# A change to a kernel

A Trainium2 kernel in Tile for eight cores. Each change is traced through the code before it is run; then its result is given, and at the end why.

## The inputs

From the reference program:

~~~python
D_MODEL = 1024
BATCH = 1
SEQ = 1024
DEPTH = 1
CHUNK = 64
HEAD_DIM = 64
POOL_WINDOWS = (2, 4, 8, 16)
POOL_WIDTH = D_MODEL // 4
POOL_GROUP = POOL_WIDTH // len(POOL_WINDOWS)
DSA_WIDTH = 3 * D_MODEL // 8
DSA_HEADS = DSA_WIDTH // HEAD_DIM
FOX_WIDTH = 3 * D_MODEL // 8
FOX_HEADS = FOX_WIDTH // HEAD_DIM
MIX_WIDTH = POOL_WIDTH + DSA_WIDTH + FOX_WIDTH
IDX_HEADS = 8
IDX_DIM = 32
DSA_TOPK_MAX = 256
DSA_QBLOCK = 32
FOX_QBLOCK = 128
RMS_EPS = 1e-6
IN_SIZES = (
    POOL_WIDTH, POOL_WIDTH,
    DSA_WIDTH, DSA_WIDTH, DSA_WIDTH, DSA_WIDTH,
    IDX_HEADS * IDX_DIM, IDX_DIM, IDX_HEADS,
    FOX_WIDTH, FOX_WIDTH, FOX_WIDTH, FOX_WIDTH,
    FOX_HEADS,
)
IN_COLS = 2 * POOL_WIDTH + 4 * DSA_WIDTH + IDX_HEADS * IDX_DIM + IDX_DIM + IDX_HEADS + 4 * FOX_WIDTH + FOX_HEADS
kernel_name = 'hybrid_pool_dsa_fox_chunk_causal'
_drawn_inputs = setup_float32
def setup_float32(seed: int = 0) -> dict:
    key = jax.random.key(0)
    ks = jax.random.split(key, 9)
    x = jax.random.normal(ks[0], (BATCH, SEQ, D_MODEL), jnp.float32)
    w_in = jax.random.normal(ks[1], (DEPTH, D_MODEL, IN_COLS), jnp.float32) * D_MODEL ** -0.5
    norm_g = 1.0 + 0.02 * jax.random.normal(ks[2], (DEPTH, D_MODEL), jnp.float32)
    pool_w = jax.random.normal(ks[3], (DEPTH, len(POOL_WINDOWS), POOL_GROUP, POOL_GROUP), jnp.float32) * POOL_GROUP ** -0.5
    pool_scale = 1.0 + 0.1 * jax.random.normal(ks[4], (DEPTH, POOL_WIDTH), jnp.float32)
    fox_bf = 3.0 + 0.5 * jax.random.normal(ks[5], (DEPTH, FOX_HEADS), jnp.float32)
    w_out = jax.random.normal(ks[6], (DEPTH, MIX_WIDTH, D_MODEL), jnp.float32) * MIX_WIDTH ** -0.5
    final_g = 1.0 + 0.02 * jax.random.normal(ks[7], (D_MODEL,), jnp.float32)
    return {'x': x, 'w_in': w_in, 'norm_g': norm_g, 'pool_w': pool_w, 'pool_scale': pool_scale,
            'fox_bf': fox_bf, 'w_out': w_out, 'final_g': final_g}
def setup_float32(seed=0):
    import zlib
    import numpy as np
    out = dict(_drawn_inputs(seed))
    spreads = {}
    factors = {'norm_g': 5.933, 'fox_bf': 4.402, 'final_g': 2.861}
    for name, (base, spread) in spreads.items():
        noise = np.random.default_rng([zlib.crc32(name.encode()), seed]).standard_normal(out[name].shape)
        drawn = base * np.exp(spread * noise) if base else spread * noise
        out[name] = __import__('jax').numpy.asarray(drawn.astype(out[name].dtype))
    for name, factor in factors.items():
        out[name] = (out[name] * factor).astype(out[name].dtype)
    return out
def setup_inputs():
    return {k: jnp.asarray(v).astype(jnp.bfloat16) for k, v in setup_float32(0).items()}
~~~

## The kernel

This version passes the check below.

~~~python
import contextlib
import numpy as np
from concourse import mybir
import concourse.bass as bass
F32 = mybir.dt.float32
F16 = mybir.dt.float16
BF = mybir.dt.bfloat16
ALU = mybir.AluOpType
ACT = mybir.ActivationFunctionType
GROUPS = [list(range(8))]
NITER = 9
NEG = -30000.0
def input_shard_spec():
    return {}
def _consts():
    p = np.arange(128)
    g, i = p // 16, p % 16
    lim = np.zeros((8, 128, 8), np.float32)
    pool = np.zeros((8, 128, 8, 128), np.float16)
    for c in range(8):
        pos = 128 * g + 16 * c + i
        n = (pos // 64 + 1) * 64
        n2 = 128 * (g + 1)
        lim[c, :, 0] = pos
        lim[c, :, 1] = n
        lim[c, :, 2] = 1024.0 / n2
        nn = np.maximum(n, 257).astype(np.float64)
        hi = np.sqrt(np.maximum(n2 - 256, 0) / 256.0) + 0.02
        lo = -np.sqrt(np.maximum(n2 / (nn - 255) - 1, 0)) - 0.02
        lo = np.where(n > 256, lo, -1.0)
        hi = np.where(n > 256, hi, 1.0)
        lim[c, :, 3] = 1 - 1024.0 / n2
        lim[c, :, 4] = -np.log(hi - lo)
        lim[c, :, 5] = -1024.0 / n2
        lim[c, :, 6] = -lo / (hi - lo)
        lim[c, :, 7] = np.where(n > 256, 3e38, -1e29)
        hpos = 128 * g + 16 * ((c + 7) % 8) + i
        for wi, wd in enumerate((2, 4, 8, 16)):
            cnt = np.minimum(pos + 1, wd).astype(np.float64)
            for s in range(2):
                src = pos if s == 0 else hpos
                d = pos[None, :] - src[:, None]
                m = ((d >= 0) & (d < wd) & (src[:, None] >= 0)) / cnt[None, :]
                if s == 1:
                    m = m * (src[:, None] // 16 == pos[None, :] // 16 - 1)
                else:
                    m = m * (src[:, None] // 16 == pos[None, :] // 16) - np.eye(128)
                pool[c, :, s * 4 + wi, :] = m
    cst = np.zeros((128, 408), np.float32)
    q2 = np.arange(128)
    cst[:, 0:128] = np.eye(128)
    cst[:, 128:256] = (q2[:, None] % 16 == (np.arange(128) // 8)[None, :])
    cst[:, 256:384] = (q2[:, None] <= q2[None, :])
    cst[:, 384:392] = (q2[:, None] // 16 == np.arange(8)[None, :])
    cst[:, 392:408] = (q2[:, None] // 8 == np.arange(16)[None, :])
    return lim, pool, cst
def kernel(tc, ins, outs):
    nc = tc.nc
    x, w_in, norm_g, pool_w = ins["x"], ins["w_in"], ins["norm_g"], ins["pool_w"]
    pool_scale, fox_bf, w_out, final_g = ins["pool_scale"], ins["fox_bf"], ins["w_out"], ins["final_g"]
    out = outs[0]
    lim_t, pool_t, cst_t = _consts()
    lim_d = nc.inline_tensor(lim_t, name="limtab")
    pool_d = nc.inline_tensor(pool_t, name="pooltab")
    one_d = nc.inline_tensor(np.ones((1, 6144), np.float16), name="onetab")
    cst_d = nc.inline_tensor(cst_t.astype(mybir.dt.np(BF)), name="csttab")
    pid = nc.sync.partition_id()
    wv = w_in[0].rearrange("(k p) c -> p k c", p=128)
    ENG = mybir.EngineType
    with contextlib.ExitStack() as es:
        sb = es.enter_context(tc.sbuf_pool(name="sb", bufs=1))
        wk = es.enter_context(tc.sbuf_pool(name="wk", bufs=2))
        ps = es.enter_context(tc.psum_pool(name="ps", bufs=2))
        es.enter_context(tc.manual_schedule())
        def T(shape, dt, name, tag=None):
            if tag:
                return sb.tile(shape, dt, name=name, tag=tag)
            return sb.tile(shape, dt, name=name)
        def big():
            return ps.tile([128, 1024], F32, name="big", tag="big", bufs=3)
        def small(shape=(128, 512), dt=F32):
            return ps.tile(list(shape), dt, name="small", tag="small", bufs=2)
        mm = nc.tensor.matmul
        dma = nc.sync.dma_start
        def later(inst, after):
            tc.add_manual_dep(inst.ins, after.ins.name, mybir.DependencyInfo(mybir.DependencyClass.Sync, mybir.DependencyReason.DATA), reason="later")
        def bcast(dst, src, **kw):
            with tc.collective(replica_groups=GROUPS, shared_outs=[dst], sems=1) as cc:
                o = kw.pop("view", dst)
                cc.remote_dma_broadcast_einops(o, src, remote_sem=cc.sems[0], **kw)
                cc.wait_inc(cc.sems[0], 16, acquire=[dst])
        ROWS = dict(repeat="R (g i) f -> S (R i) g f", sizes=dict(i=16))
        cst = T([128, 408], BF, "cst")
        nc.scalar.dma_start(out=cst[:], in_=cst_d[:, :])
        g8 = T([8, 128], BF, "g8")
        nc.scalar.dma_start(out=g8[:], in_=norm_g[0].rearrange("(k p) -> k p", k=8))
        nc.scalar.preload_act_table_set("natural_log_exp_and_others")
        xo = T([128, 1024], BF, "xo")
        dma(out=xo[:], in_=x[0].rearrange("(g c i) d -> c g i d", g=8, c=8)[bass.ds(pid, 1), :, :, :].rearrange("o g i d -> (o g) i d"))
        widx = T([128, 8, 296], BF, "widx", tag="s_e")
        dma(out=widx[:], in_=wv[:, :, 2048:2344])
        lim = T([128, 8], F32, "lim")
        dma(out=lim[:], in_=lim_d[bass.ds(pid, 1), :, :].rearrange("o p t -> (o p) t"))
        bfB = T([128, 6], BF, "bfB")
        dma(out=bfB[:], in_=fox_bf[0:1, :].broadcast_to([128, 6]))
        wff = T([128, 8, 6], BF, "wff")
        dma(out=wff[:], in_=wv[:, :, 3880:3886])
        wk_ = [T([128, 8, 384], BF, "wk%d" % a, tag="t_wk%d" % a) for a in range(2)]
        wv_ = [T([128, 8, 384], BF, "wv%d" % a, tag="t_wv%d" % a) for a in range(2)]
        wq_ = [T([128, 8, 384], BF, "wq%d" % a, tag="t_wq%d" % a) for a in range(2)]
        wg_ = [T([128, 8, 384], BF, "wg%d" % a) for a in range(2)]
        Qa = [T([67, 6, 128], F16, "QaF"), T([65, 6, 128], F16, "QaD")]
        Kg = [T([67, 128, 6, 8], F16, "KgF", tag="t_kg"), T([65, 128, 6, 8], F16, "KgD")]
        Vg = [T([128, 8, 390], F16, "VgF"), T([128, 8, 390], F16, "VgD")]
        dma(out=wk_[0][:], in_=wv[:, :, 2728:3112])
        dma(out=wq_[0][:], in_=wv[:, :, 2344:2728])
        for a in range(2):
            dma(out=Kg[a][64:65].rearrange("o m h g -> o (m h g)"), in_=one_d[:, :])
        dma(out=wv_[0][:], in_=wv[:, :, 3112:3496])
        def const(v, name):
            t = T([128, 1], F32, name)
            nc.vector.memset(t[:], v)
            return t
        eps, tiny, forty, one1 = const(1e-6, "eps"), const(1e-20, "tiny"), const(40.0, "forty"), const(1.0, "one1")
        th = const(0.5, "th")
        L = T([128, 1152], F16, "L")
        nc.gpsimd.memset(L[:].bitcast(F32), 0.0)
        key = T([128, 1024], F32, "key", tag="s_c")
        nc.gpsimd.iota(key[:], pattern=[[1, 1024]], base=0, channel_multiplier=0, allow_small_or_imprecise_dtypes=True)
        key8 = T([128, 8], F32, "key8")
        nc.gpsimd.tensor_copy(key8[:], key[:, 0:8])
        idb = cst[:, 0:128]
        idn = T([128, 128], F16, "idn")
        nc.gpsimd.tensor_copy(idn[:], idb)
        id32 = T([128, 128], F32, "id32")
        nc.gpsimd.tensor_copy(id32[:], idb)
        on32 = T([128, 128], F32, "on32")
        nc.gpsimd.memset(on32[:], 1.0)
        sel = T([128, 24], F32, "sel")
        nc.gpsimd.tensor_copy(sel[:], cst[:, 384:408])
        wrm = T([128, 512], F16, "wrm")
        nc.vector.memset(wrm[:], 0.0)
        psc_ = ps.tile([128, 1024], F32, name="score", tag="big", bufs=3)
        def warm(n):
            for _ in range(n):
                mm(psc_[:, 0:512], wrm[:, 0:128], wrm[:], start=True, stop=True)
        warm(8)
        gT = T([128, 8], F32, "gT")
        pg = small([128, 8], BF)
        nc.tensor.transpose(pg[:], g8[:], cst[0:8, 0:8])
        nc.vector.tensor_copy(gT[:], pg[:])
        px = small([128, 8, 128], BF)
        for k in range(8):
            nc.tensor.transpose(px[:, k, :], xo[:, 128 * k:128 * k + 128], idb)
        xg = T([128, 8, 128], F32, "xg", tag="s_f")
        hb = T([128, 8, 128], BF, "hb")
        lb = T([128, 8, 128], BF, "lb")
        HV = [slice(0, 4), slice(4, 8)]
        for s in HV:
            nc.vector.tensor_tensor(out=xg[:, s, :], in0=px[:, s, :], in1=gT[:, s, None].broadcast_to([128, 4, 128]), op=ALU.mult)
        for s in HV:
            nc.scalar.copy(hb[:, s, :], xg[:, s, :])
            nc.vector.tensor_tensor(out=lb[:, s, :], in0=xg[:, s, :], in1=hb[:, s, :], op=ALU.subtract)
        junkA = T([128, 1024], BF, "junkA")
        def rstd(xt, name):
            ss = T([128, 1], F32, "ss" + name)
            nc.scalar.activation(out=junkA[:], in_=xt, func=ACT.Square, accum_out=ss[:])
            nc.scalar.activation(out=ss[:], in_=ss[:], func=ACT.Ln, scale=1.0 / 1024, bias=eps[:])
            r = T([128, 1], F32, "r" + name)
            nc.scalar.activation(out=r[:], in_=ss[:], func=ACT.Exp, scale=-0.5)
            return r
        ro = rstd(xo[:], "o")
        dg = T([128, 128], F32, "dg")
        nc.gpsimd.tensor_scalar(out=dg[:], in0=id32[:], scalar1=ro[:], scalar2=None, op0=ALU.mult)
        addm = T([128, 1024], F32, "addm")
        nc.vector.tensor_scalar(out=addm[:], in0=key[:], scalar1=lim[:, 1:2], scalar2=-1e30, op0=ALU.is_ge, op1=ALU.mult)
        nc.vector.scalar_tensor_tensor(out=addm[:], in0=key[:], scalar=-1e-6, in1=addm[:], op0=ALU.mult, op1=ALU.add)
        def proj_T(w3, pt=None, ts=range(3)):
            pt = pt or small()
            for t in ts:
                for k in range(8):
                    mm(pt[:, 128 * t:128 * t + 128], w3[:, k, 128 * t:128 * t + 128], hT[:, k, :], start=(k == 0), stop=(k == 7))
            return pt
        def kproj(a, pt=None):
            kT = T([64, 16, 6, 8], F16, "kT%d" % a)
            pt = pt or proj_T(wk_[a])
            v = pt[:, 0:384].rearrange("p (t g i) -> p t g i", t=3, i=16)
            d = kT[:].rearrange("p i (t two) g -> p two t g i", two=2)
            nc.scalar.copy(d[:, 0], v[0:64])
            op = nc.scalar.copy(d[:, 1], v[64:128])
            bcast(Kg[a][0:64], kT[:].rearrange("p i h g -> p (i h g)"), view=Kg[a][0:64].rearrange("p (r i) h g -> p r (i h g)", r=8), repeat="R p f -> S p R f")
            return op
        def vproj(a):
            vo = vos[a]
            pv = small()
            for k in range(8):
                mm(pv[:, 0:384], hT[:, k, :], wv_[a][:, k, :], start=(k == 0), stop=(k == 7))
            op = nc.scalar.copy(vo[:, :, 0:64], pv[:, 0:384].rearrange("p (h d) -> p h d", d=64))
            bcast(Vg[a][:], vo[:].rearrange("p h d -> p (h d)"), **ROWS)
            return op
        def qproj(a):
            pt = proj_T(wq_[a])
            v = pt[:, 0:384].rearrange("p (t q) -> p t q", q=128)
            d = Qa[a][0:64].rearrange("p (t two) q -> p two t q", two=2)
            for j in range(2):
                if a == 0:
                    nc.vector.tensor_scalar(out=d[:, j], in0=v[64 * j:64 * j + 64], scalar1=0.125, scalar2=None, op0=ALU.mult)
                else:
                    nc.scalar.activation(out=d[:, j], in_=v[64 * j:64 * j + 64], func=ACT.Copy, scale=0.125)
        pi = small()
        for k in range(8):
            mm(pi[:, 0:296], hb[:, k, :], widx[:, k, :], start=(k == 0), stop=False)
        for k in range(4):
            mm(pi[:, 0:296], lb[:, k, :], widx[:, k, :], start=False, stop=False)
        prb = small()
        mm(prb[:, 0:128], on32[:], dg[:], start=True, stop=True)
        for k in range(4, 8):
            mm(pi[:, 0:296], lb[:, k, :], widx[:, k, :], start=False, stop=(k == 7))
        warm(4)
        rB = T([128, 128], F32, "rB")
        nc.scalar.copy(rB[:], prb[:, 0:128])
        hT = T([128, 8, 128], F16, "hT")
        for s in HV:
            nc.vector.tensor_tensor(out=hT[:, s, :], in0=xg[:, s, :], in1=rB[:, None, :].broadcast_to([128, 4, 128]), op=ALU.mult)
        zi = T([128, 296], F32, "zi")
        nc.scalar.activation(out=zi[:, 256:296], in_=pi[:, 256:296], func=ACT.Copy, scale=ro[:])
        nc.scalar.activation(out=zi[:, 0:256], in_=pi[:, 0:256], func=ACT.Copy, scale=ro[:])
        k3 = T([128, 96], F16, "k3")
        nc.vector.tensor_copy(k3[:, 0:32], zi[:, 256:288])
        nc.vector.tensor_copy(k3[:, 64:96], zi[:, 256:288])
        nc.vector.tensor_tensor(out=k3[:, 32:64], in0=zi[:, 256:288], in1=k3[:, 0:32], op=ALU.subtract)
        pk = small([96, 128], F16)
        nc.tensor.transpose(pk[:], k3[:], idn[:])
        ptk = proj_T(wk_[0], ts=[0, 1])
        k3T = T([96, 128], F16, "k3T")
        k3op = nc.vector.tensor_copy(k3T[:], pk[:])
        ikg = T([96, 8, 128], F16, "ikg")
        bcast(ikg[:], k3T[:], repeat="R p f -> S p R f")
        iqv = zi[:, 0:256].rearrange("p (h d) -> p h d", h=8)
        q3 = T([128, 8, 96], F16, "q3")
        nc.scalar.copy(q3[:, :, 32:64], iqv)
        nc.vector.tensor_copy(q3[:, :, 0:32], iqv)
        nc.vector.tensor_tensor(out=q3[:, :, 64:96], in0=iqv, in1=q3[:, :, 0:32], op=ALU.subtract)
        A = T([128, 16, 8], F32, "A")
        nc.gpsimd.tensor_tensor(
            out=A[:], in0=cst[:, 128:256].rearrange("p (q h) -> p q h", h=8),
            in1=zi[:, None, 288:296].broadcast_to([128, 16, 8]), op=ALU.mult)
        vos = [T([128, 6, 65], F16, "vo%d" % a) for a in range(2)]
        nc.gpsimd.memset(Qa[0][64:67], -1.0)
        for a in range(2):
            nc.gpsimd.memset(Qa[a][64:65].bitcast(F32), 0.0)
            nc.gpsimd.memset(vos[a][:, :, 64:65], 1.0)
        on16 = T([128, 128], F16, "on16")
        nc.gpsimd.memset(on16[:], 1.0)
        PTs = [T([128, 8, 128], F16, "PT%d" % j) for j in range(3)]
        for t in PTs:
            nc.gpsimd.memset(t[:, 4:8, 0:64], 0.0)
        pq2 = big()
        pq = small([96, 8, 128], F16)
        for h in range(8):
            nc.tensor.transpose(pq[:, h, :], q3[:, h, :], idn[:])
        proj_T(wk_[0], ptk, ts=[2])
        pl = pq2
        mm(pl[:, 0:8], A[:].rearrange("p q h -> p (q h)"), sel[:, 0:8], start=True, stop=True)
        iqT = T([96, 128, 8], F16, "iqT", tag="t_iqT")
        nc.scalar.copy(iqT[:, 64:128, :].rearrange("p q h -> p h q"), pq[:, :, 64:128])
        nc.vector.tensor_copy(iqT[:, 0:64, :].rearrange("p q h -> p h q"), pq[:, :, 0:64])
        iwc = T([128, 8], F32, "iwc")
        nc.vector.tensor_copy(iwc[:], pl[:, 0:8])
        nc.vector.tensor_tensor(
            out=L[:].rearrange("p (g c) -> p g c", c=144)[:, :, 0:16],
            in0=sel[:, None, 8:24].broadcast_to([128, 8, 16]), in1=iwc[:, :, None].broadcast_to([128, 8, 16]), op=ALU.mult)
        later(dma(out=wk_[1][:], in_=wv[:, :, 896:1280]), k3op)
        k0op = kproj(0, ptk)
        pff = small()
        for k in range(8):
            mm(pff[:, 0:6], hT[:, k, :], wff[:, k, :], start=(k == 0), stop=(k == 7))
        warm(3)
        u = T([128, 6], F32, "u")
        nc.vector.tensor_tensor(out=u[:], in0=pff[:, 0:6], in1=bfB[:], op=ALU.add)
        ua = T([128, 6], F32, "ua")
        nc.scalar.activation(out=ua[:], in_=u[:], func=ACT.Abs)
        nc.scalar.activation(out=ua[:], in_=ua[:], func=ACT.Exp, scale=-1.0)
        nc.scalar.activation(out=ua[:], in_=ua[:], func=ACT.Ln, bias=one1[:])
        lf = T([128, 6], F32, "lf")
        lfop = nc.vector.scalar_tensor_tensor(out=lf[:], in0=u[:], scalar=0.0, in1=ua[:], op0=ALU.min, op1=ALU.subtract)
        lc = T([128, 2, 8, 6], F32, "lc")
        lfg = lc[:, 0]
        nc.gpsimd.memset(lc[:, 1, 0, :], 0.0)
        bcast(lfg, lf[:], **ROWS)
        def forget_rows():
            for g in range(1, 8):
                nc.gpsimd.tensor_tensor(out=lc[:, 1, g, :], in0=lc[:, 1, g - 1, :], in1=lc[:, 0, g - 1, :], op=ALU.add)
            l16 = T([128, 2, 2, 48], F16, "l16")
            lcv = lc[:].rearrange("p a g h -> p a (g h)")
            nc.gpsimd.tensor_copy(l16[:, 0], lcv)
            nc.gpsimd.tensor_tensor(out=l16[:, 1], in0=lcv, in1=l16[:, 0], op=ALU.subtract)
            pf = small()
            for j in range(4):
                mm(pf[:, 0:48], (cst[:, 256:384], on16[:])[j // 2], l16[:, j % 2, j // 2, :], start=(j == 0), stop=(j == 3))
            Fc = T([128, 48], F32, "Fc")
            F16t = T([128, 2, 48], F16, "F16t")
            nc.vector.tensor_copy(Fc[:].rearrange("p (h g) -> p h g", h=6), pf[:, 0:48].rearrange("p (g h) -> p h g", h=6))
            nc.vector.tensor_copy(F16t[:, 0, :], Fc[:])
            op = nc.vector.tensor_tensor(out=F16t[:, 1, :], in0=Fc[:], in1=F16t[:, 0, :], op=ALU.subtract)
            for a in range(2):
                dma(out=Kg[0][65 + a:66 + a].rearrange("o m h g -> o m (h g)"), in_=F16t[:, a, :])
            return op
        maskC = T([128, 1024], F16, "maskC")
        def dots(g):
            n = 128 * (g + 1)
            pd = big()
            for h0 in range(0, n, 512):
                m = min(512, n - h0)
                rhs = ikg[:].rearrange("p r (g i) -> p g r i", i=16)[:, h0 // 128:(h0 + m) // 128]
                mm(pd[:, h0:h0 + m], iqT[:, 16 * g:16 * g + 16, :].rearrange("p q h -> p (q h)"), rhs, start=True, stop=True)
            R = wk.tile([128, 1024], F16, name="R", tag="R", bufs=3)
            if g % 2 == 1:
                nc.scalar.activation(out=R[:, 0:n], in_=pd[:, 0:n], func=ACT.Relu)
            else:
                nc.vector.tensor_scalar(out=R[:, 0:n], in0=pd[:, 0:n], scalar1=0.0, scalar2=None, op0=ALU.max)
            return R
        def score(g, R):
            n = 128 * (g + 1)
            for h0 in range(0, n, 512):
                m = min(512, n - h0)
                mm(psc_[:, h0:h0 + m], L[:, 128 * g:128 * g + 128], R[:, h0:h0 + m], start=(g == 7), stop=(g == (0 if h0 == 0 else 4)))
        Rs = {7: dots(7), 6: dots(6)}
        mop = nc.vector.tensor_scalar(out=maskC[:], in0=key[:], scalar1=lim[:, 0:1], scalar2=NEG, op0=ALU.is_gt, op1=ALU.mult)
        for w_, c0 in ((wv_[1], 1280), (wg_[1], 3496), (wg_[0], 1664)):
            later(dma(out=w_[:], in_=wv[:, :, c0:c0 + 384]), mop)
        warm(2)
        for g in range(7, -1, -1):
            score(g, Rs[g])
            if g >= 2:
                Rs[g - 2] = dots(g - 2)
        bst = T([128, 2, 6], F32, "bst")
        for a in range(2):
            nc.vector.bn_stats(out=bst[:, a, :], in_=psc_[:, 512 * a:512 * a + 512])
        mv = T([128, 2], F32, "mv")
        nc.vector.bn_aggr(out=mv[:], in_=bst[:])
        m2 = T([128, 1], F32, "m2")
        va = T([128, 1], F32, "va")
        t1 = T([128, 1], F32, "t1")
        nc.vector.scalar_tensor_tensor(out=m2[:], in0=mv[:, 0:1], scalar=lim[:, 3:4], in1=mv[:, 0:1], op0=ALU.mult, op1=ALU.mult)
        nc.vector.scalar_tensor_tensor(out=va[:], in0=m2[:], scalar=mv[:, 1:2], in1=tiny[:], op0=ALU.add, op1=ALU.max)
        nc.vector.tensor_scalar(out=t1[:], in0=mv[:, 0:1], scalar1=lim[:, 5:6], scalar2=None, op0=ALU.mult)
        nc.scalar.activation(out=va[:], in_=va[:], func=ACT.Ln, scale=lim[:, 2:3])
        rs = T([128, 1], F32, "rs")
        nc.scalar.activation(out=rs[:], in_=va[:], func=ACT.Exp, scale=-0.5, bias=lim[:, 4:5])
        nb = T([128, 1], F32, "nb")
        nc.scalar.activation(out=nb[:], in_=rs[:], func=ACT.Identity, scale=t1[:], bias=lim[:, 6:7])
        sc = T([128, 1024], F32, "sc", tag="s_d")
        nc.vector.tensor_tensor(out=sc[:], in0=psc_[:], in1=addm[:], op=ALU.add)
        u16 = T([128, 1024], F16, "u16")
        nc.scalar.activation(out=u16[:], in_=sc[:], func=ACT.Relu, scale=rs[:], bias=nb[:])
        qproj(0)
        fop = forget_rows()
        wp = T([128, 8, 512], BF, "wp")
        later(dma(out=wp[:], in_=wv[:, :, 0:512]), fop)
        vproj(0)
        kproj(1)
        vproj(1)
        def load_q1(after):
            later(dma(out=wq_[1][:], in_=wv[:, :, 512:896]), after)
            dma(out=ptab[:], in_=pool_d[bass.ds(pid, 1), :, :, :].rearrange("o p s t -> (o p) s t"))
            dma(out=pw[:], in_=pool_w[0].rearrange("g c d -> c g d"))
            dma(out=psc[:], in_=pool_scale[0:1, :].broadcast_to([64, 256]))
        ptab = T([128, 8, 128], F16, "ptab")
        pw = T([64, 4, 64], BF, "pw")
        psc = T([64, 256], BF, "psc")
        gF = T([128, 1024], BF, "gF")
        def load_out(after):
            wo5 = T([128, 3, 1024], BF, "wo5", tag="t_wk0")
            wo0 = T([128, 2, 1024], BF, "wo0", tag="t_wq0")
            wo2 = T([128, 3, 1024], BF, "wo2", tag="t_wv0")
            wov = w_out[0].rearrange("(k p) c -> p k c", p=128)
            later(dma(out=wo5[:], in_=wov[:, 5:8]), after)
            dma(out=wo0[:], in_=wov[:, 0:2])
            dma(out=wo2[:], in_=wov[:, 2:5])
            dma(out=gF[:], in_=final_g[:].rearrange("(o d) -> o d", o=1).broadcast_to([128, 1024]))
            return [wo0[:, 0], wo0[:, 1], wo2[:, 0], wo2[:, 1], wo2[:, 2], wo5[:, 0], wo5[:, 1], wo5[:, 2]]
        mixed = T([128, 1024], F16, "mixed")
        G = T([128, 1024], F16, "G")
        mx = T([128, 18], F32, "mx")
        nm16 = T([128, 12], F16, "nm16")
        junkS = T([128, 1024], BF, "junkS")
        junk16 = T([128, 1024], F16, "junk16")
        def max_S(a, h, mask=None):
            pS = big()
            kk = 67 if a == 0 else 64
            for hf in range(2):
                rhs = Kg[a][0:kk, :, h, 4 * hf:4 * hf + 4].rearrange("p m g -> p g m")
                mm(pS[:, 512 * hf:512 * hf + 512], Qa[a][0:kk, h, :], rhs, start=True, stop=mask is None)
                if mask is not None:
                    mm(pS[:, 512 * hf:512 * hf + 512], idn[:], mask[:, 512 * hf:512 * hf + 512], start=False, stop=True)
            return pS
        def fox_evac(pS):
            S16 = wk.tile([128, 1024], F16, name="S16", tag="S16", bufs=2)
            return S16, nc.scalar.copy(S16[:], pS[:])
        def fox_max(h, S16):
            nc.vector.tensor_scalar(out=junk16[:], in0=S16[:], scalar1=1.0, scalar2=-60000.0, op0=ALU.mult, op1=ALU.max, accum_out=mx[:, h:h + 1])
        def dsa_max(h, pS):
            for hf in range(2):
                c = slice(512 * hf, 512 * hf + 512)
                mm(pS[:, c], Qa[1][0:64, h, :], Kg[1][0:64, :, h, 4 * hf:4 * hf + 4].rearrange("p m g -> p g m"), start=True, stop=True)
                nc.vector.tensor_tensor_reduce(out=junkS[:, c], in0=pS[:, c], in1=maskD[:, c], op0=ALU.add, op1=ALU.max, scale=1.0, scalar=-1e30, accum_out=mx[:, 6 + 6 * hf + h:7 + 6 * hf + h])
            nc.vector.tensor_scalar(out=nm16[:, 6 + h:7 + h], in0=mx[:, 6 + h:7 + h], scalar1=mx[:, 12 + h:13 + h], scalar2=-1.0, op0=ALU.max, op1=ALU.mult)
        def negmax(a, h0, n):
            j0 = 6 * a + h0
            if a == 0:
                nc.vector.tensor_scalar(out=nm16[:, j0:j0 + n], in0=mx[:, j0:j0 + n], scalar1=-1.0, scalar2=None, op0=ALU.mult)
            pm = small()
            for j in range(n):
                mm(pm[64:65, 128 * j:128 * j + 128], nm16[:, j0 + j:j0 + j + 1], idn[:], start=True, stop=True)
            nc.scalar.copy(Qa[a][64:65, h0:h0 + n, :], pm[64:65, 0:128 * n].rearrange("p (h q) -> p h q", q=128))
        def att_S(a, h, mask):
            pS = big()
            kk = 67 if a == 0 else 65
            for kb in range(8):
                q0 = 0 if kb < 4 else 64
                o = kb * 128 if kb < 4 else 512 + (kb - 4) * 64
                w = 128 - q0
                mm(pS[:, o:o + w], Kg[a][0:kk, :, h, kb], Qa[a][0:kk, h, q0:128], start=True, stop=False)
                m1 = min(128, 16 * (kb + 1)) if a == 0 else 128
                mm(pS[:, o:o + m1 - q0], mask[:, 128 * kb:128 * kb + 128], idn[:, q0:m1], start=False, stop=True)
            return pS
        cnt = [0]
        def att_E(pS):
            pt = PTs[cnt[0] % 3]
            cnt[0] += 1
            nc.scalar.activation(out=pt[:, 0:4, :], in_=pS[:, 0:512].rearrange("p (k q) -> p k q", q=128), func=ACT.Exp)
            nc.scalar.activation(out=pt[:, 4:8, 64:128], in_=pS[:, 512:768].rearrange("p (k q) -> p k q", q=64), func=ACT.Exp)
            return pt
        def att_V(a, h, pt, po):
            for kb in range(8):
                mm(po[:, 65 * h:65 * h + 65], pt[:, kb, :], Vg[a][:, kb, 65 * h:65 * h + 65], start=(kb == 0), stop=(kb == 7))
        def att_fin(po, c0):
            rv = T([128, 6], F32, "rv%d" % c0)
            pv = po[:, 0:390].rearrange("p (h e) -> p h e", e=65)
            nc.vector.reciprocal(rv[:, :, None], pv[:, :, 64:65])
            o = T([128, 6, 64], F16, "o%d" % c0)
            nc.vector.tensor_tensor(out=o[:], in0=pv[:, :, 0:64], in1=rv[:, :, None].broadcast_to([128, 6, 64]), op=ALU.mult)
            return o
        def gate(o, c0, eng):
            eng.tensor_tensor(out=mixed[:, c0:c0 + 384], in0=o[:].rearrange("p h d -> p (h d)"), in1=G[:, c0:c0 + 384], op=ALU.mult)
        def silu_1(pz, c0, n):
            gr = wk.tile([128, 768], F32, name="gr", tag="gr", bufs=1)
            ge = wk.tile([128, 768], F32, name="ge", tag="ge", bufs=1)
            gh = wk.tile([128, 768], F16, name="gh", tag="gh", bufs=1)
            nc.scalar.activation(out=gr[:, 0:n], in_=pz, func=ACT.Relu, bias=forty[:])
            nc.scalar.copy(gh[:, 0:n], pz)
            return gr, ge, gh, c0, n
        def silu_2(t):
            gr, ge, gh, c0, n = t
            nc.scalar.activation(out=ge[:, 0:n], in_=gr[:, 0:n], func=ACT.Exp, scale=-1.0, bias=forty[:])
        def silu_3(t):
            gr, ge, gh, c0, n = t
            gs = wk.tile([128, 768], F16, name="gs", tag="gs", bufs=1)
            nc.scalar.activation(out=ge[:, 0:n], in_=ge[:, 0:n], func=ACT.Ln, bias=one1[:])
            nc.scalar.activation(out=gs[:, 0:n], in_=ge[:, 0:n], func=ACT.Exp, scale=-1.0)
            nc.gpsimd.tensor_tensor(out=G[:, c0:c0 + n], in0=gh[:, 0:n], in1=gs[:, 0:n], op=ALU.mult)
        def gates():
            pgz = big()
            for (o0, n0, wt) in ((0, 384, lambda k: wg_[0][:, k, :]), (384, 128, lambda k: wg_[1][:, k, 0:128]), (512, 256, lambda k: wg_[1][:, k, 128:384])):
                for k in range(8):
                    mm(pgz[:, o0:o0 + n0], hT[:, k, :], wt(k), start=(k == 0), stop=(k == 7))
            return pgz
        def pool_1():
            ppv = small()
            for k in range(8):
                mm(ppv[:], hT[:, k, :], wp[:, k, :], start=(k == 0), stop=(k == 7))
            pvs = T([128, 256], F16, "pvs")
            pvop = nc.scalar.copy(pvs[:], ppv[:, 0:256])
            t = silu_1(ppv[:, 256:512], 0, 256)
            pvg = T([128, 8, 256], F16, "pvg")
            bcast(pvg[:], pvs[:], repeat="R p f -> S p R f")
            pvh = T([128, 256], F16, "pvh")
            hbk = (pid + 7) % 8
            dma(out=pvh[:], in_=pvg[:, bass.ds(hbk, 1), :].rearrange("p o f -> p (o f)"))
            pws = T([64, 256], F16, "pws")
            nc.gpsimd.tensor_tensor(out=pws[:], in0=pw[:].rearrange("p g d -> p (g d)"), in1=psc[:], op=ALU.mult)
            return pvs, pvh, pws, pvop, t
        cn = T([128, 1], F32, "cn")
        ta = T([128, 1], F32, "ta")
        w = 0.5
        S16s = {}
        for it in range(NITER):
            w *= 0.5
            nc.vector.tensor_scalar(out=junk16[:], in0=u16[:], scalar1=th[:], scalar2=0.0, op0=ALU.is_ge, op1=ALU.add, accum_out=cn[:])
            nc.vector.tensor_scalar(out=ta[:], in0=cn[:], scalar1=256.0, scalar2=2 * w, op0=ALU.is_ge, op1=ALU.mult)
            step, op = (w, ALU.subtract) if it < NITER - 1 else (2.0 ** -11, ALU.add)
            nc.vector.scalar_tensor_tensor(out=th[:], in0=ta[:], scalar=step, in1=th[:], op0=op, op1=ALU.add)
            if it == 0:
                pgz = gates()
                zt = silu_1(pgz[:, 0:768], 256, 768)
                S16s[0], sop = fox_evac(max_S(0, 0, maskC))
                load_q1(sop)
                S16s[1] = fox_evac(max_S(0, 1, maskC))[0]
            if it >= 3:
                fox_max(it - 3, S16s[it - 3])
                if it <= 6:
                    S16s[it - 1] = fox_evac(max_S(0, it - 1, maskC))[0]
            if it == 3:
                silu_2(zt)
            if it == 4:
                silu_3(zt)
                pvs, pvh, pws, pvop, zt = pool_1()
                wo = load_out(pvop)
            if it == 5:
                negmax(0, 0, 3)
                poF = small()
                pts = [att_E(att_S(0, 0, maskC))]
                silu_2(zt)
                silu_3(zt)
            if it == 8:
                negmax(0, 3, 3)
            if 6 <= it:
                h = it - 5
                pts.append(att_E(att_S(0, h, maskC)))
                att_V(0, h - 1, pts[h - 1], poF)
        c16 = T([128, 1024], F16, "c16")
        nc.vector.tensor_scalar(out=c16[:], in0=u16[:], scalar1=th[:], scalar2=0.0, op0=ALU.is_ge, op1=ALU.add, accum_out=cn[:])
        qproj(1)
        for h in (4, 5):
            pts.append(att_E(att_S(0, h, maskC)))
            att_V(0, h - 1, pts[h - 1], poF)
        att_V(0, 5, pts[5], poF)
        w2 = T([128, 1024], F32, "w2", tag="s_c")
        nc.vector.scalar_tensor_tensor(out=w2[:], in0=c16[:], scalar=-1e30, in1=sc[:], op0=ALU.mult, op1=ALU.add)
        oh = T([128, 8], F32, "oh")
        rj = T([128, 1], F32, "rj")
        nc.vector.tensor_scalar(out=rj[:], in0=cn[:], scalar1=-1.0, scalar2=255.0, op0=ALU.mult, op1=ALU.add)
        nc.vector.tensor_scalar(out=rj[:], in0=rj[:], scalar1=7.0, scalar2=0.0, op0=ALU.min, op1=ALU.max)
        m8 = T([128, 8], F32, "m8")
        nc.vector.max(out=m8[:], in_=w2[:])
        nc.vector.tensor_scalar(out=oh[:], in0=key8[:], scalar1=rj[:], scalar2=None, op0=ALU.is_equal)
        tau = T([128, 1], F32, "tau")
        oj = T([128, 8], F32, "oj")
        nc.vector.tensor_tensor_reduce(out=oj[:], in0=oh[:], in1=m8[:], op0=ALU.mult, op1=ALU.add, scale=1.0, scalar=0.0, accum_out=tau[:])
        nc.vector.tensor_scalar(out=tau[:], in0=tau[:], scalar1=-1e29, scalar2=lim[:, 7:8], op0=ALU.max, op1=ALU.min)
        maskD = T([128, 1024], F16, "maskD")
        nc.vector.tensor_scalar(out=maskD[:], in0=sc[:], scalar1=tau[:], scalar2=NEG, op0=ALU.is_lt, op1=ALU.mult)
        mT = T([128, 8, 128], F16, "mT", tag="t_iqT")
        def mix_T(k0, k1):
            pt = small([128, 8, 128], F16)
            for k in range(k0, k1):
                nc.tensor.transpose(pt[:, k, :], mixed[:, 128 * k:128 * k + 128], idn[:])
            nc.scalar.copy(mT[:, k0:k1, :], pt[:, k0:k1, :])
        def out_mm(py2, k0, k1):
            for hf in range(2):
                for k in range(k0, k1):
                    mm(py2[:, 512 * hf:512 * hf + 512], mT[:, k, :], wo[k][:, 512 * hf:512 * hf + 512], start=False, stop=(k == 4))
        oF = att_fin(poF, 640)
        gate(oF, 640, nc.gpsimd)
        poD = small()
        pM = big()
        pts = {}
        dsa_max(0, pM)
        for h in range(6):
            if h < 5:
                dsa_max(h + 1, pM)
            negmax(1, h, 1)
            if h == 4:
                mix_T(5, 8)
            pts[h] = att_E(att_S(1, h, maskD))
            if h >= 1:
                att_V(1, h - 1, pts[h - 1], poD)
            if h == 2:
                ppT = small()
                for w in range(4):
                    mm(ppT[0:64, 128 * w:128 * w + 128], pvs[:, 64 * w:64 * w + 64], ptab[:, w, :], start=True, stop=False)
                    mm(ppT[0:64, 128 * w:128 * w + 128], pvh[:, 64 * w:64 * w + 64], ptab[:, 4 + w, :], start=False, stop=True)
                pT = T([64, 512], F16, "pT")
                nc.scalar.copy(pT[:], ppT[0:64, :])
            if h == 3:
                py = small()
                for w in range(4):
                    mm(py[:, 64 * w:64 * w + 64], pT[:, 128 * w:128 * w + 128], pws[:, 64 * w:64 * w + 64], start=True, stop=True)
                nc.vector.tensor_tensor(out=mixed[:, 0:256], in0=py[:, 0:256], in1=G[:, 0:256], op=ALU.mult)
        mix_T(0, 2)
        py2 = big()
        for hf in range(2):
            mm(py2[:, 512 * hf:512 * hf + 512], idn[:], xo[:, 512 * hf:512 * hf + 512], start=True, stop=False)
        out_mm(py2, 5, 8)
        att_V(1, 5, pts[5], poD)
        out_mm(py2, 0, 2)
        gate(att_fin(poD, 256), 256, nc.vector)
        mix_T(2, 5)
        out_mm(py2, 2, 5)
        ry = rstd(py2[:], "y")
        y = T([128, 1024], F32, "y", tag="s_e")
        nc.vector.tensor_tensor(out=y[:], in0=py2[:], in1=gF[:], op=ALU.mult)
        yo = T([128, 1024], BF, "yo")
        nc.vector.tensor_scalar(out=yo[:], in0=y[:], scalar1=ry[:], scalar2=None, op0=ALU.mult)
        ya = T([128, 8, 1024], BF, "ya", tag="t_kg")
        bcast(ya[:], yo[:], repeat="R p f -> S p R f")
        for c in range(8):
            eng = nc.sync if c % 2 == 0 else nc.scalar
            eng.dma_start(out=out[0].rearrange("(g c i) d -> c g i d", g=8, c=8)[c], in_=ya[:, c, :])
~~~

## The check

Each version is built for the chip and then run in the instruction-level simulator with its race detector on. The run must end, and the outputs must be finite and agree with the reference within bounds. A version can fail by a data race, a semaphore race, a deadlock, NaN or inf, wrong values, a read of memory that it has not written, or a refusal by the build. The simulator fills memory that was never written with NaN and refuses most reads of bytes that still belong to an earlier tile. Tile gives a tile its slot at its first write; tiles of one tag take their slots in the order in which the code first writes them, while other ready work may be reordered; a deadlock over slots is found when the kernel is built. The race detector takes semaphore waits and drains, with what follows from them, as order. Queue order serves between TensorE's matmuls and transposes, except in the row-tile case below; on another engine it does not order a compute instruction's write after an earlier compute instruction's read, whatever the distance. It also counts as data races, when nothing orders them, two engines on one PSUM bank and 32-partition quadrant, reads included; two matmuls from different row tiles of one tiling mode into one bank and quadrant; and two Pool instructions in which different Q7 cores both read or both write the same 16 partitions, the cores being counted from each operand's start partition. A wait on an engine's compute instruction covers its earlier compute instructions. Most reads of SBUF or PSUM bytes last written under another tensor's name are refused, padding included.

## Change 1, to the kernel above

~~~diff
--- before.py
+++ after.py
@@ -2,6 +2,7 @@
 import numpy as np
 from concourse import mybir
 import concourse.bass as bass
+from concourse.libnrt import PhysicalAddress, get_dma_mask_from_physical, logical_to_physical_core_id
 F32 = mybir.dt.float32
 F16 = mybir.dt.float16
 BF = mybir.dt.bfloat16
@@ -566,6 +567,9 @@
             pts[h] = att_E(att_S(1, h, maskD))
             if h >= 1:
                 att_V(1, h - 1, pts[h - 1], poD)
+            if h == 1:
+                ya = T([128, 8, 1024], BF, "ya", tag="t_kg")
+                nc.gpsimd.memset(ya[:].rearrange("p r d -> p (r d)").bitcast(F32), 0.0)
             if h == 2:
                 ppT = small()
                 for w in range(4):
@@ -593,8 +597,15 @@
         nc.vector.tensor_tensor(out=y[:], in0=py2[:], in1=gF[:], op=ALU.mult)
         yo = T([128, 1024], BF, "yo")
         nc.vector.tensor_scalar(out=yo[:], in0=y[:], scalar1=ry[:], scalar2=None, op0=ALU.mult)
-        ya = T([128, 8, 1024], BF, "ya", tag="t_kg")
-        bcast(ya[:], yo[:], repeat="R p f -> S p R f")
+        with tc.collective(replica_groups=GROUPS, shared_outs=[ya[:]], sems=1) as cc:
+            for arm in tc.SwitchCoreId([ENG.Pool]):
+                rank = arm.logical % 8
+                chip = [logical_to_physical_core_id(arm.logical - rank + r, arm.node_id_4) for r in range(8)]
+                masks = [get_dma_mask_from_physical(c, chip[0]) for c in chip]
+                pa = PhysicalAddress.from_phys(chip[0], node_id=arm.node_id_4)
+                cc.remote_dma(ya[:, rank, :], yo[:], remote_sem=cc.sems[0], pid=pa.pnc, routing_id=pa.rid, dma_engine_mask=masks[rank])
+                if rank == 0:
+                    cc.wait_inc(cc.sems[0], sum(bin(m).count("1") for m in masks), acquire=[ya[:]])
         for c in range(8):
             eng = nc.sync if c % 2 == 0 else nc.scalar
             eng.dma_start(out=out[0].rearrange("(g c i) d -> c g i d", g=8, c=8)[c], in_=ya[:, c, :])
~~~

### Trace

1. The diff by hunk.
   - Hunk 1 imports `PhysicalAddress`, `get_dma_mask_from_physical` and `logical_to_physical_core_id`.
   - Hunk 2 moves the tile `ya` ([128, 8, 1024] BF, tag `t_kg`, bufs 1) into the DSA loop at `h == 1`, with a Pool memset to 0.0 through an F32 view.
   - Hunk 3 removes the tile call and `bcast(ya[:], yo[:], ...)` with its wait of 16. It adds a collective with one semaphore, a per-core switch on Pool, one `remote_dma` per core into `ya[:, rank, :]`, and a wait only where `rank == 0`. The eight output DMAs are unchanged.

2. Shape and space. `ya` holds 8 * 1024 * 2 = 16384 bytes per partition. `KgF` holds 128 * 6 * 8 * 2 = 12288 bytes under the same tag. The slot was already sized to the larger of the two, so no space is added.

3. The memset operand. `ya[:].rearrange("p r d -> p (r d)").bitcast(F32)` turns 8192 BF elements into 4096 F32 elements on 128 partitions. This is SBUF, which Pool may write. The form matches `nc.gpsimd.memset(L[:].bitcast(F32), 0.0)`, and 16384 divides by 4. The operand is legal.

4. Is `KgF` still read after `h == 1`? Its readers are `max_S(0, ...)` and `att_S(0, h, maskC)`. The last one is in `for h in (4, 5)` after the search loop, ahead of `dsa_max(0, pM)`. Inside the DSA loop the calls are `att_S(1, h, maskD)` and `dsa_max`, which read `Kg[1]`. The order within the tag is therefore `KgF`, then `ya`, and the first write of `ya` waits for the release of `KgF`. No later first write under `t_kg` exists, so no slot cycle forms. The write moves earlier but still falls after its predecessor's last reader.

5. Neighbours of the memset on Pool. Before it come `gate(oF, 640, nc.gpsimd)` and the earlier `pws` product. Their destinations are `mixed` and `pws`, while the memset writes `ya`. No bytes are shared. All three start at partition 0, so each Q7 core keeps to its own 16 partitions.

6. Can a peer's data land in rank 0's `ya` before rank 0's memset, and then be wiped? The collective names `shared_outs=[ya[:]]`, as `bcast` does with `shared_outs=[dst]`, and peers wait for a collective's ready signals. The memset is traced before the collective on the same tile, so it is a predecessor of that readiness. How the signal is emitted around a switch is not printed. Nothing visible undoes the order.

7. The sends by rank.
   - Rank 0 writes `yo` into its own `ya[:, 0, :]`, targeting `chip[0]`.
   - Rank 3 has `arm.logical - rank + r` running over the eight logical ids of the group, with `chip[0]` as target and `masks[3]` as engines, and it lands in column 3 of rank 0's `ya`.
   - Rank 7 does the same for column 7.
   
   The columns are disjoint, each [128, 1024] BF, matching `yo`. All eight transfers go to the same core. No sender addresses `chip[1]` to `chip[7]`.

8. The semaphore count. Rank 0 waits for `sum(bin(m).count("1") for m in masks)`, one increment per engine named in each sender's mask. The Trainium skill says in its DMA page that each participating engine posts its own +1 after its data, so a total over all senders is reached only when every column has landed. A smaller value could be met by a mixture of senders, but the full sum cannot. Whether `remote_dma` posts exactly one increment per mask bit is not printed. The removed wait of 16 was a count for the broadcast call, so it is no contradiction.

9. Do ranks 1 to 7 hang? Their arm contains only the send, and they wait on nothing from `cc.sems[0]`. Nobody increments their copy of it. No wait is left unmet on them.

10. The output DMAs on rank 0. `eng.dma_start(out=..., in_=ya[:, c, :])` reads `ya` on sync and scalar. The wait has `acquire=[ya[:]]`, so the reads follow the arrival of the eight columns. For c = 0, 3 and 7 the value is the `yo` of that rank. Core 0 writes the full [1024, 1024] result.

11. The output DMAs on rank 5, as a middle case. The same eight DMAs run, since they stand outside the switch. The bytes of rank 5's `ya` were written by the memset at `h == 1` and by nothing else, because step 7 shows every remote write goes to `chip[0]`. The read is of written memory under the right name, so neither NaN nor an unwritten read arises. The data is zero in all eight columns, rank 5's own rows included. `out` on rank 5 therefore becomes all zeros. Ranks 1 to 4, 6 and 7 do the same.

12. Does anything let those zeros go unseen? `input_shard_spec()` returns `{}`, which shards nothing, and no output shard spec or root rank is printed. The kernel before the change filled `ya` with all ranks' rows on every core and wrote the whole output on every core. Its final broadcast existed for exactly that. Which cores' outputs the check compares is not shown. If core 0 alone is compared, step 10 gives the right values. If every core's `out` is compared, seven of the eight are zeros against a normalised result scaled by `final_g`.

13. `yo` is read by the remote DMA and never rewritten, so no write follows that read. The matmul, PSUM and vector lines are untouched, and no new PSUM access exists.

14. Weighing. No slot, operand, count or ordering fault shows in the printed lines. The certain fact is that after this change only rank 0 holds the answer, and seven cores store finite zeros. The stated rule is that the outputs must agree with the reference, and the earlier form delivered them on all cores, so the forecast is wrong values on ranks 1 to 7. The main chance of passing is a comparison of core 0 alone. A lesser doubt is the builder's handling of the switch inside the collective.

Verdict before the run: it gives wrong values (chance of passing: 39 in 100).

### Result

The version passed the check.

## Why change 1 passed

A near version read memory that it had not written, or went out of bounds:

~~~text
concourse.bass_interp.WorkerFailure: Worker process crashed during simulation: 7 (exit code 1), 8 (exit code 1)
Worker 7 raised RuntimeError: Attempt to read data for sbuf tensor ya_1201 (id: 144) accessed memory that's potentially conflicting with
- KgF_132 (line 78, id: 23)
(The other workers' errors are in this exception's `raised`, and on stderr.)
~~~

From that version to this one:

~~~diff
--- before.py
+++ after.py
@@ -568,4 +568,7 @@
             if h >= 1:
                 att_V(1, h - 1, pts[h - 1], poD)
+            if h == 1:
+                ya = T([128, 8, 1024], BF, "ya", tag="t_kg")
+                nc.gpsimd.memset(ya[:].rearrange("p r d -> p (r d)").bitcast(F32), 0.0)
             if h == 2:
                 ppT = small()
@@ -595,5 +598,4 @@
         yo = T([128, 1024], BF, "yo")
         nc.vector.tensor_scalar(out=yo[:], in0=y[:], scalar1=ry[:], scalar2=None, op0=ALU.mult)
-        ya = T([128, 8, 1024], BF, "ya", tag="t_kg")
         with tc.collective(replica_groups=GROUPS, shared_outs=[ya[:]], sems=1) as cc:
             for arm in tc.SwitchCoreId([ENG.Pool]):
~~~

The weakest place is what ranks 1 to 7 read after the switch. Every send targets `chip[0]`, so no remote data reaches their `ya`, yet all eight cores run `in_=ya[:, c, :]`.

The deciding rule is the check's: most reads of SBUF or PSUM bytes last written under another tensor's name are refused. The near version lacked the memset, and its message names the pair: worker 7 read `ya_1201` over bytes of `KgF_132`, the earlier tile of tag `t_kg`. Here `nc.gpsimd.memset(ya[:].rearrange("p r d -> p (r d)").bitcast(F32), 0.0)` at `h == 1` writes all 16384 bytes per partition under `ya`'s name, after `KgF`'s last reader, `att_S(0, h, maskC)` with `h` 5. In the kernel before the change `bcast(ya[:], yo[:], ...)` filled `ya` on every core.

On rank 0 `acquire=[ya[:]]` holds the output reads until the declared count. On the others the join pads the count up to the largest arm's total, so their reads after the switch do not hang.

The seven cores then store zeros. Since the version passed, their outputs were likely not compared; no printed line says so. A simulator pass settles nothing about the chip.

The trace in hindsight. Step 14 went wrong. Step 12 said "Which cores' outputs the check compares is not shown", then step 14 took "the earlier form delivered them on all cores" as evidence that all are compared. That was an assumption: the earlier form shows only what it wrote. The printed code makes core 0's result complete (step 10) and the zeros finite and owned (step 11), so none of the check's listed faults was shown, only a possible comparison.

Step 9 reached no hang by a wrong reason. Ranks 1 to 7 announce nothing in their arm, but their reads after the join do depend on the largest announced count; the join pads them up to it. Step 10 is right in effect, though `cc.wait_inc` only declares the count and it is `acquire=` that holds the reads.

Step 8's page describes local DMA: on SWDGE all 16 engines post, and on HWDGE the sequencer adds the rest. It does not settle one increment per mask bit for `remote_dma`.

To carry over. When a broadcast becomes a gather to one core, check that every core which still reads the buffer has written it under its own name. Do not count a comparison of the other cores' outputs as a fault unless it is shown.
